# A change to a kernel

A Trainium2 kernel in Tile for eight cores. Each change is traced through the code before it is run; then its result is given, and at the end why.

## The inputs

From the reference program:

~~~python
D_MODEL = 1024
BATCH = 1
SEQ = 256
DEPTH = 1
CHUNK = 64
CONV_DIM = D_MODEL // 2
CONV_WIDTH = 3
ATTN_HEADS = 8
HEAD_DIM = 64
ATTN_DIM = ATTN_HEADS * HEAD_DIM
Q_BLOCK = 128
IN_SPLITS = (CONV_DIM, CONV_DIM, CONV_DIM, ATTN_DIM, ATTN_DIM, ATTN_DIM, ATTN_HEADS, D_MODEL, D_MODEL)
IN_COLS = sum(IN_SPLITS)
N_EXPERTS = 32
TOP_K = 4
D_FF = D_MODEL
SWIGLU_ALPHA = 1.702
SWIGLU_LIMIT = 7.0
ROUTE_BLOCK = 256
RMS_EPS = 1e-5
kernel_name = "hybrid_gated_conv_fox_moe_block"
_drawn_inputs = setup_float32
def setup_float32(seed: int = 0) -> dict:
    key = jax.random.key(0)
    ks = jax.random.split(key, 16)
    f32 = jnp.float32
    nrm = lambda k, shp, s: jax.random.normal(k, shp, f32) * s
    return {
        "x": nrm(ks[0], (BATCH, SEQ, D_MODEL), 1.0),
        "g_mix": 1.0 + nrm(ks[1], (D_MODEL,), 0.02),
        "w_in": nrm(ks[2], (D_MODEL, IN_COLS), D_MODEL ** -0.5),
        "conv_w": nrm(ks[3], (CONV_WIDTH, CONV_DIM), CONV_WIDTH ** -0.5),
        "b_f": 3.0 + nrm(ks[4], (ATTN_HEADS,), 0.5),
        "w_conv_o": nrm(ks[5], (CONV_DIM, D_MODEL), CONV_DIM ** -0.5),
        "w_attn_o": nrm(ks[6], (ATTN_DIM, D_MODEL), ATTN_DIM ** -0.5),
        "w_out": nrm(ks[7], (D_MODEL, D_MODEL), D_MODEL ** -0.5),
        "g_ffn": 1.0 + nrm(ks[8], (D_MODEL,), 0.02),
        "w_router": nrm(ks[9], (D_MODEL, N_EXPERTS), D_MODEL ** -0.5),
        "b_router": nrm(ks[10], (N_EXPERTS,), 0.01),
        "w_gate_up": nrm(ks[11], (N_EXPERTS, D_MODEL, 2 * D_FF), D_MODEL ** -0.5),
        "b_gate_up": nrm(ks[12], (N_EXPERTS, 2 * D_FF), 0.01),
        "w_down": nrm(ks[13], (N_EXPERTS, D_FF, D_MODEL), D_FF ** -0.5),
        "b_down": nrm(ks[14], (N_EXPERTS, D_MODEL), 0.01),
        "g_final": 1.0 + nrm(ks[15], (D_MODEL,), 0.02),
    }
def setup_float32(seed=0):
    import zlib
    import numpy as np
    out = dict(_drawn_inputs(seed))
    spreads = {}
    factors = {'b_gate_up': 8.0, 'b_down': 8.0, 'g_final': 2.861}
    for name, (base, spread) in spreads.items():
        noise = np.random.default_rng([zlib.crc32(name.encode()), seed]).standard_normal(out[name].shape)
        drawn = base * np.exp(spread * noise) if base else spread * noise
        out[name] = __import__('jax').numpy.asarray(drawn.astype(out[name].dtype))
    for name, factor in factors.items():
        out[name] = (out[name] * factor).astype(out[name].dtype)
    return out
def setup_inputs():
    return {k: jnp.asarray(v).astype(jnp.bfloat16) for k, v in setup_float32(0).items()}
~~~

## The kernel

This version passes the check below.

~~~python
import numpy as np
import ml_dtypes
import concourse.bass as bass
import concourse.tile as tile
from concourse import mybir
ALL = ("core_a", "core_b", "hbm")
F32 = mybir.dt.float32
BF = mybir.dt.bfloat16
U32 = mybir.dt.uint32
ALU = mybir.AluOpType
AF = mybir.ActivationFunctionType
AX = mybir.AxisListType
GROUPS = [list(range(8))]
D = 1024
S = 256
NE = 4
CAP = 64
BIG = 16384.0
def input_shard_spec():
    return {
        "conv_w": (None, ALL),
        "b_f": (ALL,),
        "w_conv_o": (None, ALL),
        "w_attn_o": (None, ALL),
        "w_out": (None, ALL),
        "w_router": (ALL, None),
        "w_gate_up": (ALL, None, None),
        "b_gate_up": (ALL, None),
        "w_down": (ALL, None, None),
        "b_down": (ALL, None),
    }
def _constants():
    p = np.arange(128)
    ident = np.eye(128, dtype=np.float32)
    mask = np.where(p[None, :] <= p[:, None], 0.0, -1e30)
    k = np.arange(256)
    nu = np.where(p[:, None] <= k[None, :], -1.0, 0.0)
    strict = np.where(p[:, None] < p[None, :], 1.0, 0.0)
    cbf = np.concatenate([ident, mask, nu, strict], axis=1).astype(ml_dtypes.bfloat16)
    blk = np.where(p[:, None] // 4 == p[None, :] // 4, 1.0 / D, 0.0)
    tab = np.zeros((8, 128, 204), np.float32)
    for r in range(8):
        tab[r, :, 0:128] = blk
        tab[r, :, 128:192] = np.arange(CAP) - BIG
        tab[r, :, 192:196] = 4 * r + np.arange(4)
        oh = ident[:, 16 * r : 16 * r + 16].astype(ml_dtypes.bfloat16)
        tab[r, :, 196:204] = np.ascontiguousarray(oh).view(np.float32)
    return cbf, tab
def kernel(tc, ins, outs):
    nc = tc.nc
    out = outs[0][:, :, :]
    ins = {k: a[tuple(slice(None) for _ in a.shape)] for k, a in ins.items()}
    v, s, g, pe, sy = nc.vector, nc.scalar, nc.gpsimd, nc.tensor, nc.sync
    cbf_np, tab_np = _constants()
    cbf_d = nc.inline_tensor(cbf_np, name="cbf")
    tab_d = nc.inline_tensor(tab_np, name="tab")
    x = ins["x"][0]
    w_in = ins["w_in"]
    SP = mybir.EngineType.SP
    with (
        tc.sbuf_pool(name="c", bufs=1) as c,
        tc.sbuf_pool(name="w", bufs=27) as wp,
        tc.sbuf_pool(name="t", bufs=2) as tp,
        tc.psum_pool(name="ps", bufs=4) as ps,
    ):
        pid = sy.partition_id()
        pid_g = g.partition_id()
        def t1(shape, dt, name):
            return c.tile(shape, dt, name=name)
        x_sb = t1([128, 2, D], BF, "x_sb")
        cbf = t1([128, 640], BF, "cbf_sb")
        bf_sb = t1([128, 1], BF, "bf_sb")
        vecs = t1([24, 128], BF, "vecs")
        wm = t1([128, 8, 648], BF, "wm")
        woc = t1([128, 8, 128], BF, "woc")
        wo = t1([128, 8, 128], BF, "wo")
        xs = t1([128, 2, 128], BF, "xs")
        wr = t1([128, 32], BF, "wr")
        br = t1([128, 32], BF, "br")
        tab = t1([128, 204], F32, "tab")
        bgu = t1([NE, 2048], BF, "bgu")
        bd = t1([NE, D], BF, "bd")
        gfin = t1([128, 256], BF, "gfin")
        ones = t1([128, 128], BF, "ones")
        nh = t1([128, 2], F32, "nh")
        up = t1([128, 258], F32, "up")
        sel = t1([128, 1032], BF, "sel")
        v.memset(vecs[:], 0.0)
        s.dma_start(out=vecs[0:8, :], in_=ins["g_mix"].rearrange("(k p) -> k p", p=128))
        s.dma_start(out=vecs[8:16, :], in_=ins["g_ffn"].rearrange("(k p) -> k p", p=128))
        g.dma_start(out=vecs[18:21, 64:128], in_=ins["conv_w"])
        g.dma_start(out=bf_sb[:], in_=ins["b_f"].partition_broadcast(128))
        g.dma_start(out=vecs[16:17, :], in_=ins["g_ffn"].rearrange("(k p) -> k p", p=128)[bass.ds(pid_g, 1), :])
        v.memset(ones[:], 1.0)
        v.memset(nh[:], -0.5)
        v.memset(up[64:128, 0:2], 0.0)
        v.memset(sel[:], 0.0)
        w3 = w_in.rearrange("(k p) n -> p k n", p=128)
        def win(dst, n, src, mult):
            sy.dma_start(out=wm[:, :, dst : dst + n], in_=w3[:, :, bass.ds(pid * mult + src, n)])
        gu_t, dn_t = [], []
        with tc.manual_schedule(engines={SP}):
            sy.dma_start(out=x_sb[:], in_=x.rearrange("(p t) d -> p t d", t=2))
            sy.dma_start(out=cbf[:], in_=cbf_d[:, :])
            win(640, 1, 3072, 1)
            win(576, 64, 2560, 64)
            win(0, 64, 1536, 64)
            win(64, 64, 512, 64)
            win(128, 64, 2048, 64)
            win(192, 64, 1024, 64)
            win(256, 64, 0, 64)
            win(320, 128, 3080, 128)
            win(448, 128, 4104, 128)
            sy.dma_start(out=woc[0:64], in_=ins["w_attn_o"].rearrange("(r p) n -> p r n", p=64))
            sy.dma_start(out=woc[64:128], in_=ins["w_conv_o"].rearrange("(r p) n -> p r n", p=64))
            sy.dma_start(out=wo[:], in_=ins["w_out"].rearrange("(k p) n -> p k n", p=128))
            sy.dma_start(
                out=xs[:], in_=x.rearrange("(p t) d -> p t d", t=2)[:, :, bass.ds(pid * 128, 128)]
            )
            sy.dma_start(out=wr[:], in_=ins["w_router"])
            hist = []
            def stream(shape, src):
                wt = wp.tile([128, 2048], BF, name="wt")
                n = shape[0] * shape[1]
                dst = wt[:, 0:n].rearrange("p (k n) -> p k n", k=shape[0])
                i = sy.dma_start(out=dst, in_=src.rearrange("(k p) n -> p k n", p=128))
                back = 3
                if len(hist) >= back:
                    tc.add_manual_dep(
                        i.ins,
                        hist[-back].ins.name,
                        mybir.DependencyInfo(mybir.DependencyClass.Sync, mybir.DependencyReason.DATA),
                        reason="few in flight",
                    )
                hist.append(i)
                return dst
            for e in range(NE):
                row = []
                for k in range(8):
                    row.append(stream((1, 2048), ins["w_gate_up"][e, k * 128 : (k + 1) * 128, :])[:, 0, :])
                gu_t.append(row)
                row = []
                for j in range(4):
                    d = stream((2, 1024), ins["w_down"][e, j * 256 : (j + 1) * 256, :])
                    row += [d[:, 0, :], d[:, 1, :]]
                dn_t.append(row)
        g.dma_start(out=br[:], in_=ins["b_router"].partition_broadcast(128))
        g.dma_start(out=tab[:], in_=tab_d[:, :, :].rearrange("r p e -> p r e")[:, bass.ds(pid_g, 1), :].rearrange("p r e -> p (r e)"))
        g.dma_start(out=bgu[:], in_=ins["b_gate_up"])
        g.dma_start(out=bd[:], in_=ins["b_down"])
        g.dma_start(
            out=gfin[:],
            in_=ins["g_final"].rearrange("(q c) -> q c", q=4).unsqueeze(0).to_broadcast([32, 4, 256]),
        )
        ident = cbf[:, 0:128]
        mask = cbf[:, 128:256]
        nu = cbf[:, 256:512]
        strict = cbf[:, 512:640]
        blk = tab[:, 0:128]
        iotam = tab[:, 128:192]
        ids = tab[:, 192:196]
        oh16 = tab[:, 196:204].bitcast(BF)
        def psa(shape, dt=F32):
            return ps.tile(shape, dt, tag="a", name="psa")
        def psb(shape, dt=F32):
            return ps.tile(shape, dt, tag="b", name="psb")
        junk = t1([128, D], BF, "junk")
        junk2 = t1([128, D], BF, "junk2")
        ssq = t1([128, 2], F32, "ssq")
        s.activation(ssq[:], nh[:], AF.Exp)
        s.activation(junk[:], x_sb[:, 0, :], AF.Square, accum_out=ssq[:, 0:1])
        v.tensor_tensor_reduce(junk2[:], x_sb[:, 1, :], x_sb[:, 1, :], 1.0, 0.0, ALU.mult, ALU.add, ssq[:, 1:2])
        rs1 = t1([128, 2], F32, "rs1")
        v.tensor_scalar(rs1[:], ssq[:], 1.0 / D, 1e-5, ALU.mult, ALU.add)
        g.tensor_tensor(rs1[:], rs1[:], nh[:, 0:rs1.shape[1]], ALU.pow)
        xn = t1([128, 2, D], BF, "xn")
        for t in range(2):
            v.tensor_scalar(xn[:, t, :], x_sb[:, t, :], rs1[:, t : t + 1], None, ALU.mult)
        vtp = psa([128, 24], BF)
        pe.transpose(vtp[:], vecs[:], ident[0:24, 0:24])
        vT = t1([128, 24], F32, "vT")
        v.tensor_copy(vT[:], vtp[:])
        gmf = vT[:, 0:8]
        gff = vT[:, 8:16]
        gfsf = vT[:, 16:17]
        bff = t1([128, 1], F32, "bff")[:]
        v.tensor_copy(bff, bf_sb[:])
        cwf = vT[:, 18:21]
        hT = t1([128, 8, 256], BF, "hT")
        for k2 in range(2):
            tr = psb([128, 4, 256], BF)
            for kk in range(4):
                for t in range(2):
                    k = k2 * 4 + kk
                    pe.transpose(tr[:, kk, t * 128 : (t + 1) * 128], xn[:, t, k * 128 : (k + 1) * 128], ident)
            for kk in range(4):
                k = k2 * 4 + kk
                ho = hT[:, k, :].rearrange("q (p t) -> q t p", t=2)
                hi = tr[:, kk, :].rearrange("q (t p) -> q t p", t=2)
                if kk % 2 == 0:
                    v.tensor_scalar(ho, hi, gmf[:, k : k + 1], None, ALU.mult)
                else:
                    s.activation(ho, hi, AF.Copy, scale=gmf[:, k : k + 1])
        vf = psb([128, 2, 65])
        for t in range(2):
            for k in range(8):
                pe.matmul(vf[:, t, :], hT[:, k, t * 128 : (t + 1) * 128], wm[:, k, 576:641], start=(k == 0), stop=(k == 7))
        def proj(c0):
            o = psa([128, 256])
            for k in range(8):
                pe.matmul(o[:], wm[:, k, c0 : c0 + 128], hT[:, k, :], start=(k == 0), stop=(k == 7))
            return o
        z = t1([128, 2], F32, "z")
        v.tensor_scalar(z[:], vf[:, :, 64], bff, None, ALU.add)
        az = t1([128, 2], F32, "az")
        v.scalar_tensor_tensor(az[:], z[:], -1.0, z[:], ALU.mult, ALU.max)
        ez = t1([128, 2], F32, "ez")
        s.activation(ez[:], az[:], AF.Exp, scale=-1.0)
        lz = t1([128, 2], F32, "lz")
        s.activation(lz[:], ez[:], AF.Ln, bias=1.0)
        lf = t1([128, 2], F32, "lf")
        v.scalar_tensor_tensor(lf[:], z[:], 0.0, lz[:], ALU.min, ALU.subtract)
        lf4 = t1([128, 4], BF, "lf4")
        v.tensor_copy(lf4[:, 0:2], lf[:])
        v.tensor_tensor(lf4[:, 2:4], lf[:], lf4[:, 0:2], ALU.subtract)
        lfb = t1([128, 4, 128], BF, "lfb")
        v.tensor_copy(lfb[:], lf4[:].unsqueeze(2).to_broadcast([128, 4, 128]))
        vsb = t1([128, 2, 64], BF, "vsb")
        v.tensor_copy(vsb[:], vf[:, :, 0:64])
        qcc = proj(0)
        kcx = proj(128)
        xcb = proj(192)
        qT = t1([64, 256], BF, "qT")
        kT = t1([64, 256], BF, "kT")
        s.activation(qT[:], qcc[0:64, :], AF.Copy, scale=0.125)
        s.activation(kT[:], kcx[0:64, :], AF.Copy)
        ccs = t1([128, 256], F32, "ccs")
        s.activation(ccs[64:128, :], qcc[64:128, :], AF.Copy)
        v.tensor_tensor(up[64:128, 2:258], ccs[64:128, :], kcx[64:128, :], ALU.mult)
        a0 = t1([128, 256], F32, "a0")
        a1 = t1([128, 256], F32, "a1")
        snd1 = t1([128, 256], BF, "snd1")
        v.tensor_scalar(a0[64:128, :], up[64:128, 0:256], cwf[64:128, 0:1], None, ALU.mult)
        v.scalar_tensor_tensor(a1[64:128, :], up[64:128, 1:257], cwf[64:128, 1:2], a0[64:128, :], ALU.mult, ALU.add)
        v.scalar_tensor_tensor(a0[64:128, :], up[64:128, 2:258], cwf[64:128, 2:3], a1[64:128, :], ALU.mult, ALU.add)
        v.tensor_tensor(snd1[64:128, :], a0[64:128, :], xcb[64:128, :], ALU.mult)
        pT0 = psb([128, 2, 128], BF)
        pT1 = psb([128, 128], BF)
        pn = []
        for qt in range(2):
            nk = 128 * (qt + 1)
            sc = psb([128, nk])
            pe.matmul(sc[:], qT[:, qt * 128 : qt * 128 + 128], kT[:, 0:nk], start=True, stop=False)
            for hl in range(2):
                pe.matmul(sc[:], lfb[:, 2 * hl, :], nu[:, 0:nk], start=False, stop=False)
                if qt == 1:
                    pe.matmul(sc[:, 128:256], lfb[:, 2 * hl + 1, :], nu[:, 0:128], start=False, stop=False)
            pe.matmul(sc[:, nk - 128 : nk], ident, mask, start=False, stop=True)
            nm = t1([128, 1], F32, f"nm{qt}")
            v.reduce_max(nm[:], sc[:], axis=AX.X, negate=True)
            pr = t1([128, nk], BF, f"pr{qt}")
            sm = t1([128, 1], F32, f"sm{qt}")
            s.activation(pr[:], sc[:], AF.Exp, bias=nm[:], accum_out=sm[:])
            v.reciprocal(sm[:], sm[:])
            pnq = t1([128, nk], BF, f"pn{qt}")
            v.tensor_scalar(pnq[:], pr[:], sm[:], None, ALU.mult)
            pn.append(pnq)
            pe.transpose(pT0[:, qt, :], pnq[:, 0:128], ident)
            if qt == 1:
                pe.transpose(pT1[:], pnq[:, 128:256], ident)
        pt0 = t1([128, 256], BF, "pt0")
        pt1 = t1([128, 128], BF, "pt1")
        v.tensor_copy(pt0[:], pT0[:].rearrange("p a b -> p (a b)"))
        s.activation(pt1[:], pT1[:], AF.Copy)
        oT = psb([64, 256])
        pe.matmul(oT[:], vsb[:, 0, :], pt0[:], start=True, stop=False)
        pe.matmul(oT[:, 128:256], vsb[:, 1, :], pt1[:], start=False, stop=True)
        v.tensor_copy(snd1[0:64, :], oT[:])
        def gather8(send, recv, pat, mode):
            with tc.collective(replica_groups=GROUPS, shared_outs=[recv], sems=1) as cc:
                (sem,) = cc.sems
                inc = cc.remote_dma_broadcast_einops(recv, send, remote_sem=sem, **{mode: pat})
                cc.wait_inc(sem, inc, acquire=[recv])
        rc1 = t1([128, 8, 256], BF, "rc1")
        gather8(snd1[:], rc1[:], "R p f -> S p R f", "repeat")
        gcp = proj(320)
        gap = proj(448)
        tg = t1([128, 2, 256], F32, "tg")
        s.activation(tg[:, 0, :], gcp[:], AF.Tanh, scale=0.5)
        s.activation(tg[:, 1, :], gap[:], AF.Tanh, scale=0.5)
        v.tensor_scalar(tg[:], tg[:], 0.5, 0.5, ALU.mult, ALU.add)
        yc = psa([128, 256])
        ya = psa([128, 256])
        for r in range(8):
            pe.matmul(ya[:], woc[0:64, r, :], rc1[0:64, r, :], start=(r == 0), stop=(r == 7))
        for r in range(8):
            pe.matmul(yc[:], woc[64:128, r, :], rc1[64:128, r, :], start=(r == 0), stop=(r == 7))
        m0 = t1([128, 256], F32, "m0")
        m1 = t1([128, 256], F32, "m1")
        snd2 = t1([128, 256], BF, "snd2")
        v.tensor_tensor(m1[:], tg[:, 1, :], ya[:], ALU.mult)
        v.tensor_tensor(m0[:], tg[:, 0, :], yc[:], ALU.mult)
        v.tensor_tensor(
            snd2[:].rearrange("q (t p) -> q p t", t=2),
            m0[:].rearrange("q (p t) -> q p t", t=2),
            m1[:].rearrange("q (p t) -> q p t", t=2),
            ALU.add,
        )
        rc2 = t1([128, 8, 256], BF, "rc2")
        gather8(snd2[:], rc2[:], "R p f -> S p R f", "repeat")
        x2T = psa([128, 256])
        for t in range(2):
            pe.matmul(x2T[:, t * 128 : t * 128 + 128], xs[:, t, :], ident, start=(t == 0), stop=False)
        for r in range(8):
            pe.matmul(x2T[:], wo[:, r, :], rc2[:, r, :], start=False, stop=(r == 7))
        x2 = psa([128, 2, 128])
        pe.matmul(x2[:], ident, xs[:], start=True, stop=False)
        for r in range(8):
            for t in range(2):
                pe.matmul(x2[:, t, :], rc2[:, r, t * 128 : t * 128 + 128], wo[:, r, :], start=False, stop=(r == 7 and t == 1))
        xf = t1([128, 256], F32, "xf")
        v.tensor_scalar(xf[:], x2T[:], gfsf, None, ALU.mult)
        xhi = t1([128, 256], BF, "xhi")
        v.tensor_copy(xhi[:], xf[:])
        xlo = t1([128, 256], BF, "xlo")
        v.tensor_tensor(xlo[:], xf[:], xhi[:], ALU.subtract)
        snd3 = t1([128, 194], F32, "snd3")
        snd3b = snd3[:].bitcast(BF)
        lgp = psb([128, 2, 32])
        for t in range(2):
            pe.matmul(lgp[:, t, :], xhi[:, t * 128 : t * 128 + 128], wr[:], start=True, stop=False)
            pe.matmul(lgp[:, t, :], xlo[:, t * 128 : t * 128 + 128], wr[:], start=False, stop=True)
        for t in range(2):
            s.activation(junk[:, 0:128], x2[:, t, :], AF.Square, accum_out=snd3[:, 192 + t : 193 + t])
        s.activation(snd3b[:, 0:256], x2[:].rearrange("p a b -> p (a b)"), AF.Copy)
        v.tensor_copy(snd3[:, 128:192], lgp[:].rearrange("p a b -> p (a b)"))
        rc3 = t1([128, 8, 194], F32, "rc3")
        gather8(snd3[:], rc3[:], "R p f -> S p R f", "repeat")
        xg = rc3[:].rearrange("p r f -> p (r f)").bitcast(BF).rearrange("p (r f) -> p r f", r=8)
        lg = t1([128, 66], F32, "lg")
        v.tensor_reduce(lg[:], rc3[:, :, 128:194].rearrange("p r f -> p f r"), AX.X, ALU.add)
        rst = t1([128, 2], F32, "rst")
        v.tensor_scalar(rst[:], lg[:, 64:66], 1.0 / D, 1e-5, ALU.mult, ALU.add)
        g.tensor_tensor(rst[:], rst[:], nh[:, 0:rst.shape[1]], ALU.pow)
        brf = t1([128, 32], F32, "brf")
        v.tensor_copy(brf[:], br[:])
        logit = t1([128, 2, 32], F32, "logit")
        v8 = t1([128, 2, 8], F32, "v8")
        i8 = t1([128, 2, 8], U32, "i8")
        for t in range(2):
            v.scalar_tensor_tensor(logit[:, t, :], lg[:, t * 32 : t * 32 + 32], rst[:, t : t + 1], brf[:], ALU.mult, ALU.add)
            v.max(v8[:, t, :], logit[:, t, :])
            v.max_index(i8[:, t, :], v8[:, t, :], logit[:, t, :])
        i4 = t1([128, 2, 4], F32, "i4")
        v.tensor_copy(i4[:], i8[:, :, 0:4])
        eq = t1([128, 2, NE, 4], F32, "eq")
        for t in range(2):
            v.tensor_tensor(
                eq[:, t],
                i4[:, t, :].unsqueeze(1).to_broadcast([128, NE, 4]),
                ids.unsqueeze(2).to_broadcast([128, NE, 4]),
                ALU.is_equal,
            )
        mk = t1([128, 2, NE], F32, "mk")
        v.tensor_reduce(mk[:], eq[:], AX.X, ALU.add)
        mkb = t1([128, 2, NE], BF, "mkb")
        v.tensor_copy(mkb[:], mk[:])
        pos = psb([128, 2, NE])
        pe.matmul(pos[:, 0, :], strict, mkb[:, 0, :], start=True, stop=True)
        pe.matmul(pos[:, 1, :], ones[:], mkb[:, 0, :], start=True, stop=False)
        pe.matmul(pos[:, 1, :], strict, mkb[:, 1, :], start=False, stop=True)
        posm = t1([128, 2, NE], F32, "posm")
        v.scalar_tensor_tensor(posm[:], mk[:], -BIG, pos[:], ALU.mult, ALU.add)
        og = t1([128, 2, NE, CAP], BF, "og")
        for t in range(2):
            for e in range(NE):
                v.tensor_scalar(og[:, t, e, :], iotam, posm[:, t, e : e + 1], rst[:, t : t + 1], ALU.is_equal, ALU.mult)
        xe = hT
        for k2 in range(4):
            gp = psa([128, 2, NE * CAP])
            for kk in range(2):
                k = 2 * k2 + kk
                for t in range(2):
                    pe.matmul(
                        gp[:, kk, :],
                        xg[:, k, t * 128 : t * 128 + 128],
                        og[:, t].rearrange("p e j -> p (e j)"),
                        start=(t == 0),
                        stop=(t == 1),
                    )
            for kk in range(2):
                k = 2 * k2 + kk
                if kk == 0:
                    v.tensor_scalar(xe[:, k, :], gp[:, kk, :], gff[:, k : k + 1], None, ALU.mult)
                else:
                    s.activation(xe[:, k, :], gp[:, kk, :], AF.Copy, scale=gff[:, k : k + 1])
        nv = t1([128, 2], F32, "nv")
        v.tensor_scalar(nv[:], v8[:, :, 0], -1.0, None, ALU.mult)
        e4 = t1([128, 2, 4], F32, "e4")
        es = t1([128, 2], F32, "es")
        for t in range(2):
            s.activation(e4[:, t, :], v8[:, t, 0:4], AF.Exp, bias=nv[:, t : t + 1], accum_out=es[:, t : t + 1])
        v.reciprocal(es[:], es[:])
        gt = t1([128, 2, NE], F32, "gt")
        gte = t1([128, 2, NE, 4], F32, "gte")
        for t in range(2):
            v.scalar_tensor_tensor(
                gte[:, t],
                eq[:, t],
                es[:, t : t + 1],
                e4[:, t, :].unsqueeze(1).to_broadcast([128, NE, 4]),
                ALU.mult,
                ALU.mult,
            )
        v.tensor_reduce(gt[:], gte[:], AX.X, ALU.add)
        gtb = t1([128, 2, NE], BF, "gtb")
        v.tensor_copy(gtb[:], gt[:])
        gth = t1([128, 2, NE], F32, "gth")
        v.tensor_scalar(gth[:], gt[:], 0.5, None, ALU.mult)
        pg = t1([128, 2, NE, CAP], BF, "pg")
        for t in range(2):
            for e in range(NE):
                v.tensor_scalar(pg[:, t, e, :], iotam, posm[:, t, e : e + 1], gth[:, t, e : e + 1], ALU.is_equal, ALU.mult)
        gTp = psa([NE, 2, 128], BF)
        for t in range(2):
            pe.transpose(gTp[:, t, :], gtb[:, t, :], ident)
        gT = t1([NE, 2, 128], BF, "gT")
        s.activation(gT[:], gTp[:], AF.Copy)
        sT = t1([CAP, NE, 2, 128], BF, "sT")
        sTp = psa([CAP, NE, 2, 128], BF)
        for e in range(NE):
            for t in range(2):
                pe.transpose(sTp[:, e, t, :], pg[:, t, e, :], ident)
        s.activation(sT[:], sTp[:], AF.Copy)
        comb = [[psb([128, 512]) for h in range(2)] for t in range(2)]
        for t in range(2):
            for h in range(2):
                pe.matmul(comb[t][h][:], gT[:, t, :], bd[:, h * 512 : h * 512 + 512], start=True, stop=False, skip_group_check=True)
        for e in range(NE):
            pg_ = psa([128, 8, CAP])
            pu_ = psa([128, 8, CAP])
            for h, o in ((0, pg_), (1, pu_)):
                for m in range(8):
                    pe.matmul(
                        o[:, m, :],
                        bgu[:, h * 1024 + m * 128 : h * 1024 + m * 128 + 128],
                        ident[0:NE, e : e + 1].to_broadcast([NE, CAP]),
                        start=(m == 0),
                        stop=False,
                        skip_group_check=True,
                    )
            for k in range(8):
                for h, o in ((0, pg_), (1, pu_)):
                    for m in range(8):
                        pe.matmul(
                            o[:, m, :],
                            gu_t[e][k][:, h * 1024 + m * 128 : h * 1024 + m * 128 + 128],
                            xe[:, k, e * CAP : (e + 1) * CAP],
                            start=False,
                            stop=(k == 7 and m == 7),
                            skip_group_check=True,
                        )
            gg = tp.tile([128, 8, CAP], F32, name="gg")
            th = tp.tile([128, 8, CAP], F32, name="th")
            uu = tp.tile([128, 8, CAP], F32, name="uu")
            act = tp.tile([128, 8, CAP], BF, name="act")
            v.tensor_scalar(gg[:], pg_[:], 7.0, None, ALU.min)
            s.activation(th[:], gg[:], AF.Tanh, scale=0.851)
            v.tensor_scalar(uu[:], pu_[:], 7.0, -7.0, ALU.min, ALU.max)
            v.scalar_tensor_tensor(uu[:], uu[:], 1.0, gg[:], ALU.add, ALU.mult)
            v.scalar_tensor_tensor(act[:], th[:], 1.0, uu[:], ALU.add, ALU.mult)
            y = tp.tile([CAP, D], BF, name="y")
            yp = [psa([CAP, 512]) for h in range(2)]
            for k in range(8):
                for h in range(2):
                    pe.matmul(yp[h][:], act[:, k, :], dn_t[e][k][:, h * 512 : h * 512 + 512], start=(k == 0), stop=(k == 7))
            v.tensor_copy(y[:, 0:512], yp[0][:])
            s.activation(y[:, 512:1024], yp[1][:], AF.Copy)
            for h in range(2):
                for t in range(2):
                    pe.matmul(
                        comb[t][h][:], sT[:, e, t, :], y[:, h * 512 : h * 512 + 512], start=False, stop=(e == NE - 1), skip_group_check=True
                    )
        snd4 = x_sb[:].rearrange("p t (q c) -> p (t q) c", q=4)
        for h in range(2):
            for t in range(2):
                dst = snd4[:, t * 4 + h * 2 : t * 4 + h * 2 + 2, :].rearrange("p a b -> p (a b)")
                if t == 0:
                    v.tensor_copy(dst, comb[t][h][:])
                else:
                    s.activation(dst, comb[t][h][:], AF.Copy)
        rc4 = xn[:].rearrange("p t (q c) -> p (t q) c", q=4)
        gather8(snd4, rc4, "R (S p) g c -> S (p g) R c", "rearrange")
        v.tensor_copy(
            sel[:].rearrange("p (g x) -> p g x", x=129)[:, :, 0:128:8], oh16.unsqueeze(1).to_broadcast([128, 8, 16])
        )
        red = psa([128, 256])
        for gi in range(8):
            t, q = gi // 4, gi % 4
            pe.matmul(
                red[:].rearrange("p (r c) -> p r c", r=2),
                sel[:, gi * 128 : gi * 128 + 128],
                xg[:, 2 * q : 2 * q + 2, t * 128 : t * 128 + 128],
                start=(gi == 0),
                stop=False,
                skip_group_check=True,
            )
        for r in range(8):
            pe.matmul(red[:], ident, rc4[:, r, :], start=False, stop=(r == 7), skip_group_check=True)
        fs = t1([128, 1], F32, "fs")
        s.activation(junk[:, 0:256], red[:], AF.Square, accum_out=fs[:])
        rp = psa([128, 1])
        pe.matmul(rp[:], blk, fs[:], start=True, stop=True)
        rf = t1([128, 1], F32, "rf")
        v.tensor_scalar(rf[:], rp[:], 1e-5, None, ALU.add)
        g.tensor_tensor(rf[:], rf[:], nh[:, 0:rf.shape[1]], ALU.pow)
        snd5 = t1([128, 256], BF, "snd5")
        v.scalar_tensor_tensor(snd5[:], red[:], rf[:], gfin[:], ALU.mult, ALU.mult)
        rc5 = rc1
        gather8(snd5[:], rc5[:], "R p f -> S p R f", "repeat")
        sy.dma_start(out=out[0].rearrange("(s p t) (q c) -> (p t q) s c", t=2, s=8, q=4), in_=rc5[:])
~~~

## The check

Each version is built for the chip and then run in the instruction-level simulator with its race detector on. The run must end, and the outputs must be finite and agree with the reference within bounds. A version can fail by a data race, a semaphore race, a deadlock, NaN or inf, wrong values, a read of memory that it has not written, or a refusal by the build. The simulator fills memory that was never written with NaN and refuses most reads of bytes that still belong to an earlier tile. Tile gives a tile its slot at its first write; tiles of one tag take their slots in the order in which the code first writes them, while other ready work may be reordered; a deadlock over slots is found when the kernel is built.

## Change 1, to the kernel above

~~~diff
--- before.py
+++ after.py
@@ -36,7 +36,10 @@
     k = np.arange(256)
     nu = np.where(p[:, None] <= k[None, :], -1.0, 0.0)
     strict = np.where(p[:, None] < p[None, :], 1.0, 0.0)
-    cbf = np.concatenate([ident, mask, nu, strict], axis=1).astype(ml_dtypes.bfloat16)
+    hh, pp, tt, qq = p // 64, (p % 64) // 4, (p // 2) % 2, p % 2
+    perm = np.zeros((128, 128), np.float32)
+    perm[p, pp * 8 + tt * 4 + hh * 2 + qq] = 1.0
+    cbf = np.concatenate([ident, mask, nu, strict, perm], axis=1).astype(ml_dtypes.bfloat16)
     blk = np.where(p[:, None] // 4 == p[None, :] // 4, 1.0 / D, 0.0)
     tab = np.zeros((8, 128, 204), np.float32)
     for r in range(8):
@@ -68,7 +71,7 @@
         def t1(shape, dt, name):
             return c.tile(shape, dt, name=name)
         x_sb = t1([128, 2, D], BF, "x_sb")
-        cbf = t1([128, 640], BF, "cbf_sb")
+        cbf = t1([128, 768], BF, "cbf_sb")
         bf_sb = t1([128, 1], BF, "bf_sb")
         vecs = t1([24, 128], BF, "vecs")
         wm = t1([128, 8, 648], BF, "wm")
@@ -78,7 +81,7 @@
         wr = t1([128, 32], BF, "wr")
         br = t1([128, 32], BF, "br")
         tab = t1([128, 204], F32, "tab")
-        bgu = t1([NE, 2048], BF, "bgu")
+        bgu = t1([64, 128], BF, "bgu")
         bd = t1([NE, D], BF, "bd")
         gfin = t1([128, 256], BF, "gfin")
         ones = t1([128, 128], BF, "ones")
@@ -98,7 +101,6 @@
         w3 = w_in.rearrange("(k p) n -> p k n", p=128)
         def win(dst, n, src, mult):
             sy.dma_start(out=wm[:, :, dst : dst + n], in_=w3[:, :, bass.ds(pid * mult + src, n)])
-        gu_t, dn_t = [], []
         with tc.manual_schedule(engines={SP}):
             sy.dma_start(out=x_sb[:], in_=x.rearrange("(p t) d -> p t d", t=2))
             sy.dma_start(out=cbf[:], in_=cbf_d[:, :])
@@ -134,19 +136,32 @@
                     )
                 hist.append(i)
                 return dst
+            def load_gu(e):
+                gu_t[e] = [stream((1, 2048), ins["w_gate_up"][e, k * 128 : (k + 1) * 128, :])[:, 0, :] for k in range(8)]
+            def load_dn(e):
+                row = {}
+                if e < NE - 1:
+                    for j in range(4):
+                        d = stream((2, 1024), ins["w_down"][e, j * 256 : (j + 1) * 256, :])
+                        for i in range(2):
+                            for h in range(2):
+                                row[2 * j + i, h] = d[:, i, h * 512 : h * 512 + 512]
+                else:
+                    for h in range(2):
+                        for k0, n in ((0, 4), (4, 2), (6, 2)):
+                            d = stream((n, 512), ins["w_down"][e, k0 * 128 : (k0 + n) * 128, h * 512 : h * 512 + 512])
+                            for i in range(n):
+                                row[k0 + i, h] = d[:, i, :]
+                dn_t[e] = row
+            gu_t, dn_t = {}, {}
+            load_gu(0)
             for e in range(NE):
-                row = []
-                for k in range(8):
-                    row.append(stream((1, 2048), ins["w_gate_up"][e, k * 128 : (k + 1) * 128, :])[:, 0, :])
-                gu_t.append(row)
-                row = []
-                for j in range(4):
-                    d = stream((2, 1024), ins["w_down"][e, j * 256 : (j + 1) * 256, :])
-                    row += [d[:, 0, :], d[:, 1, :]]
-                dn_t.append(row)
+                if e + 1 < NE:
+                    load_gu(e + 1)
+                load_dn(e)
         g.dma_start(out=br[:], in_=ins["b_router"].partition_broadcast(128))
         g.dma_start(out=tab[:], in_=tab_d[:, :, :].rearrange("r p e -> p r e")[:, bass.ds(pid_g, 1), :].rearrange("p r e -> p (r e)"))
-        g.dma_start(out=bgu[:], in_=ins["b_gate_up"])
+        g.dma_start(out=bgu[:], in_=ins["b_gate_up"].rearrange("e (m p) -> (e m) p", p=128))
         g.dma_start(out=bd[:], in_=ins["b_down"])
         g.dma_start(
             out=gfin[:],
@@ -156,6 +171,7 @@
         mask = cbf[:, 128:256]
         nu = cbf[:, 256:512]
         strict = cbf[:, 512:640]
+        perm = cbf[:, 640:768]
         blk = tab[:, 0:128]
         iotam = tab[:, 128:192]
         ids = tab[:, 192:196]
@@ -426,29 +442,28 @@
             pe.transpose(gTp[:, t, :], gtb[:, t, :], ident)
         gT = t1([NE, 2, 128], BF, "gT")
         s.activation(gT[:], gTp[:], AF.Copy)
-        sT = t1([CAP, NE, 2, 128], BF, "sT")
-        sTp = psa([CAP, NE, 2, 128], BF)
-        for e in range(NE):
+        sT = t1([128, 2, 2, 128], BF, "sT")
+        sTp = psa([128, 2, 2, 128], BF)
+        for e2 in range(2):
             for t in range(2):
-                pe.transpose(sTp[:, e, t, :], pg[:, t, e, :], ident)
+                pe.transpose(sTp[:, e2, t, :], pg[:, t, 2 * e2 : 2 * e2 + 2, :].rearrange("p e j -> p (e j)"), ident)
         s.activation(sT[:], sTp[:], AF.Copy)
         comb = [[psb([128, 512]) for h in range(2)] for t in range(2)]
         for t in range(2):
             for h in range(2):
                 pe.matmul(comb[t][h][:], gT[:, t, :], bd[:, h * 512 : h * 512 + 512], start=True, stop=False, skip_group_check=True)
-        for e in range(NE):
+        def gate_up(e):
             pg_ = psa([128, 8, CAP])
             pu_ = psa([128, 8, CAP])
             for h, o in ((0, pg_), (1, pu_)):
-                for m in range(8):
-                    pe.matmul(
-                        o[:, m, :],
-                        bgu[:, h * 1024 + m * 128 : h * 1024 + m * 128 + 128],
-                        ident[0:NE, e : e + 1].to_broadcast([NE, CAP]),
-                        start=(m == 0),
-                        stop=False,
-                        skip_group_check=True,
-                    )
+                pe.matmul(
+                    o[:],
+                    bgu[:],
+                    ident[0:64, e * 16 + h * 8 : e * 16 + h * 8 + 8].unsqueeze(2).to_broadcast([64, 8, CAP]),
+                    start=True,
+                    stop=False,
+                    skip_group_check=True,
+                )
             for k in range(8):
                 for h, o in ((0, pg_), (1, pu_)):
                     for m in range(8):
@@ -469,44 +484,73 @@
             v.tensor_scalar(uu[:], pu_[:], 7.0, -7.0, ALU.min, ALU.max)
             v.scalar_tensor_tensor(uu[:], uu[:], 1.0, gg[:], ALU.add, ALU.mult)
             v.scalar_tensor_tensor(act[:], th[:], 1.0, uu[:], ALU.add, ALU.mult)
-            y = tp.tile([CAP, D], BF, name="y")
-            yp = [psa([CAP, 512]) for h in range(2)]
+            return act
+        ys = {}
+        def down(e, act, h):
+            if (e // 2, h) not in ys:
+                ys[e // 2, h] = tp.tile([128, 512], BF, name=f"y{h}")
+            y = ys[e // 2, h]
+            r = slice((e % 2) * 64, (e % 2) * 64 + 64)
+            yp = psa([128, 512])
             for k in range(8):
-                for h in range(2):
-                    pe.matmul(yp[h][:], act[:, k, :], dn_t[e][k][:, h * 512 : h * 512 + 512], start=(k == 0), stop=(k == 7))
-            v.tensor_copy(y[:, 0:512], yp[0][:])
-            s.activation(y[:, 512:1024], yp[1][:], AF.Copy)
-            for h in range(2):
-                for t in range(2):
-                    pe.matmul(
-                        comb[t][h][:], sT[:, e, t, :], y[:, h * 512 : h * 512 + 512], start=False, stop=(e == NE - 1), skip_group_check=True
-                    )
-        snd4 = x_sb[:].rearrange("p t (q c) -> p (t q) c", q=4)
-        for h in range(2):
+                pe.matmul(yp[r, :], act[:, k, :], dn_t[e][k, h], start=(k == 0), stop=(k == 7))
+            if h == 0:
+                v.tensor_copy(y[r, :], yp[r, :])
+            else:
+                s.activation(y[r, :], yp[r, :], AF.Copy)
+        def combine(e2, h):
             for t in range(2):
-                dst = snd4[:, t * 4 + h * 2 : t * 4 + h * 2 + 2, :].rearrange("p a b -> p (a b)")
+                pe.matmul(comb[t][h][:], sT[:, e2, t, :], ys[e2, h][:], start=False, stop=(e2 == 1), skip_group_check=True)
+        snd4 = x_sb[:].rearrange("p h (g c) -> p (h g) c", g=4)
+        rc4 = xn[:].rearrange("p t (q c) -> p (t q) c", q=4)
+        def send_half(h):
+            for t in range(2):
+                dst = snd4[:, h * 4 + t * 2 : h * 4 + t * 2 + 2, :].rearrange("p a b -> p (a b)")
                 if t == 0:
                     v.tensor_copy(dst, comb[t][h][:])
                 else:
                     s.activation(dst, comb[t][h][:], AF.Copy)
-        rc4 = xn[:].rearrange("p t (q c) -> p (t q) c", q=4)
-        gather8(snd4, rc4, "R (S p) g c -> S (p g) R c", "rearrange")
+            gather8(snd4[:, h * 4 : h * 4 + 4, :], rc4[h * 64 : h * 64 + 64], "R (S p) g c -> S (p g) R c", "rearrange")
+        def fold(h):
+            for r in range(8):
+                pe.matmul(
+                    red[:], perm[h * 64 : h * 64 + 64, :], rc4[h * 64 : h * 64 + 64, r, :], start=False, stop=(h == 1 and r == 7), skip_group_check=True
+                )
         v.tensor_copy(
             sel[:].rearrange("p (g x) -> p g x", x=129)[:, :, 0:128:8], oh16.unsqueeze(1).to_broadcast([128, 8, 16])
         )
-        red = psa([128, 256])
-        for gi in range(8):
-            t, q = gi // 4, gi % 4
-            pe.matmul(
-                red[:].rearrange("p (r c) -> p r c", r=2),
-                sel[:, gi * 128 : gi * 128 + 128],
-                xg[:, 2 * q : 2 * q + 2, t * 128 : t * 128 + 128],
-                start=(gi == 0),
-                stop=False,
-                skip_group_check=True,
-            )
-        for r in range(8):
-            pe.matmul(red[:], ident, rc4[:, r, :], start=False, stop=(r == 7), skip_group_check=True)
+        with tc.manual_schedule(engines={mybir.EngineType.PE}):
+            act = {0: gate_up(0)}
+            act[1] = gate_up(1)
+            for h in range(2):
+                down(0, act[0], h)
+            act[2] = gate_up(2)
+            for h in range(2):
+                down(1, act[1], h)
+            act[3] = gate_up(3)
+            for h in range(2):
+                combine(0, h)
+            for h in range(2):
+                down(2, act[2], h)
+            red = psa([128, 256])
+            for gi in range(8):
+                t, q = gi // 4, gi % 4
+                pe.matmul(
+                    red[:].rearrange("p (r c) -> p r c", r=2),
+                    sel[:, gi * 128 : gi * 128 + 128],
+                    xg[:, 2 * q : 2 * q + 2, t * 128 : t * 128 + 128],
+                    start=(gi == 0),
+                    stop=False,
+                    skip_group_check=True,
+                )
+            down(3, act[3], 0)
+            combine(1, 0)
+            send_half(0)
+            down(3, act[3], 1)
+            combine(1, 1)
+            send_half(1)
+            fold(0)
+            fold(1)
         fs = t1([128, 1], F32, "fs")
         s.activation(junk[:, 0:256], red[:], AF.Square, accum_out=fs[:])
         rp = psa([128, 1])
~~~

### Trace

1. The hunks in order.
- `_constants`: adds `perm`, 128x128, as a fifth block of `cbf`; the SBUF tile widens from 640 to 768 columns.
- `bgu`: `[NE, 2048]` becomes `[64, 128]`, loaded through `"e (m p) -> (e m) p"`.
- Streams: `load_gu`, `load_dn`, with order gu0, gu1, dn0, gu2, dn1, gu3, dn2, dn3. `dn3` is cut into six tiles of tag `wt`.
- `sT`/`sTp`: `[64, 4, 2, 128]` becomes `[128, 2, 2, 128]`, with expert pairs on partitions.
- `gate_up(e)`: one bias matmul per bank instead of eight.
- `down(e, act, h)`: `yp` is one `psa` tile, rows 0-63 or 64-127; `y0`/`y1` are tags of pool `t`.
- `combine`, `send_half`, `fold`: the fourth gather becomes two halves, and `red` collects both through `perm`.
- A PE `manual_schedule` block fixes the order of these matmuls.

2. Space. `cbf` grows by 256 bytes per partition; `bgu` shrinks from 4096 to 256; `sT` shrinks from 2048 to 1024; `y` goes from 2 x 2048 to 2 x 1024 + 2 x 1024. Usage falls.

3. Bias operand: are rows and columns right? Row `e*16 + m'` of `bgu` holds b_gate_up[e, m'*128 : m'*128+128]. The moving operand is `ident[0:64, e * 16 + h * 8 : e * 16 + h * 8 + 8]` broadcast to `[64, 8, CAP]`, 512 columns. For e=0, h=0 it picks rows 0-7; for e=2, h=1 rows 40-47; for e=3, h=1 rows 56-63. Then o[p, m, j] = bgu[row m, p], as before. `start=True` covers the whole 2 KiB bank, and the k matmuls accumulate with `start=False`.

4. Could the stream order deadlock on 27 slots? Tiles 0-7 are gu0, 8-15 gu1, 16-19 dn0, 20-27 gu2, 28-31 dn1, 32-39 gu3, 40-43 dn2, 44-49 dn3. Tile 27 (gu2, k=7) needs tile 0, freed by `gate_up(0)`. Tiles 32-39 need 5-12, freed by gates 0 and 1. Tiles 40-43 need 13-16, the last freed by `down(0, ., .)`. Tiles 44-49 need 17-22, freed by `down(0)` and `gate_up(2)`. PE order is gate 0, gate 1, down 0, gate 2, down 1, gate 3, so every releaser precedes its consumer. No cycle. The dependency on the third stream back always points backwards.

5. `load_dn(3)` shapes: (4, 512) fills 2048 columns, (2, 512) fills 1024; source rows `k0*128 : (k0+n)*128`, columns `h*512` onward. Keys (0..7, h) are all set, and `dn_t[e][k, h]` reads them. For e=0, `row[2*j+i, h]` slices 512 of 1024. Every key has its writer.

6. Slots of tag "a" (four banks). gate 0 takes two and gate 1 two; `down(0,0)` takes one freed by the DVE reads `gg` and `uu` of gate 0. The DVE writer of `act[2]` needs `act[0]` free (bufs=2), and both `down(0, ...)` calls precede `gate_up(2)` on PE. `act[3]` likewise follows `down(1, ...)`. `red` takes one bank before `down(3,0)` and keeps it; the two remaining `yp` tiles use others. `comb` holds all four of tag "b", and nothing after it asks for more. No deadlock.

7. `down` with odd e: is output at partitions 64-127 legal? `act[:, k, :]` has 64 columns and K=128; the output starts at partition 64. The Trainium skill on TensorE says the output's start partition is the column tile, at 0/32/64/96. Even and odd experts use different `yp` tiles. `y[r, :]` is copied lane to lane. `ys[0, h]` is filled by experts 0 and 1 before `combine(0, h)`, and `ys[1, h]` by 2 and 3 before `combine(1, h)`. No row is unwritten.

8. `combine`: `sTp[:, e2, t, :]` transposes `pg[:, t, 2*e2 : 2*e2+2, :]` as (e j), so partition 64*(e%2)+j matches `y`'s row. K=128 sums both experts. Values agree.

9. The half gathers: do layouts agree? `snd4` places comb[t][h] at chunks h*4+t*2 and the next. The receive pattern gives partition p*4+g in the half, with g = t*2+qq. `perm` maps that to pp*8+tt*4+hh*2+qq; the old index was p*8+t*4+q with q = 2h+qq. For h=1, pp=15, t=1, qq=1: 120+4+2+1 = 127. It matches the `(p t q)` order of `gfin` and the output. The 64 receive rows are (16 p)(4 g). All of `rc4` is written before it is read; `send_half(1)` writes the other half of `x_sb` than gather 0 sends. `fold(0)` waits on gather 0, whose data comes from matmuls earlier on PE; no cycle.

10. `fold`: which parts of the array write `red`? The lines are `pe.matmul(red[:], perm[h * 64 : h * 64 + 64, :], rc4[h * 64 : h * 64 + 64, r, :], start=False, ...)`. For h=0, r=0..7 the operands start at partition 0 with K=64: row tile 0. For h=1, r=0..7 they start at partition 64: row tile 64. Both write all 128 partitions and the 256 columns of `red`, one bank. Does anything order the last `fold(0)` matmul before the first of `fold(1)`?

11. In program order they are neighbours: `fold(0)` r=7, then `fold(1)` r=0. `manual_schedule` fixes issue order only. `fold(1)` also waits for gather 1, which depends on `down(3, ., 1)` and `send_half(1)`, never on `fold(0)`. When both halves have arrived, that wait holds nothing. The Trainium skill on PSUM says different row tiles cannot access the same bank at once, that software must synchronise them, and that two such TensorE writes raise `PSUM_COLLISION` or give silently wrong sums. It also says matmuls of distinct row groups run concurrently, a few ns apart.

12. Does completion in program order close it? It states that starts and ends are monotone, yet the spans of distinct row tiles overlap. With N=256 the second streams into `red` while the first still does. Nor does the automatic tracking close it: two TensorE instructions in one bank get queue order alone, which is enough except across row tiles. No engine reads `red` between the folds, so no semaphore chain falls between them.

13. Neighbouring cases. `ya` uses rows 0-63 and `yc` rows 64-127, but each has its own `psa` tile. The `sel` matmuls use K=128, the whole array, so `fold(0)` after them is not a second row tile of the same mode. The bias matmul has K=64 at row 0, then K=128. Only `fold` puts row tiles 0 and 64 of one mode in one `psa` tile.

14. Weighing. Layouts, slots, values and stream order close. What remains is the unordered pair `fold(0)` r=7 and `fold(1)` r=0 in the bank of `red`: a PSUM bank conflict that no wait separates. Whether they overlap depends on the arrival of half 1, but the missing order holds on every schedule. The forecast is a race report on `red`; the chief doubt is whether the detector models row tiles.

Verdict before the run: it fails with a data race (chance of passing: 27 in 100).

### Result

The version failed with a data race.

~~~text
concourse.bass_interp.WorkerRaceCondition: Worker process crashed during simulation: 2 (exit code 1), 3 (exit code 1), 4 (exit code 1), 5 (exit code 1), 6 (exit code 1), 7 (exit code 1), 8 (exit code 1)
Worker 2 raised bass_rust.PsumBankConflict: PSUM bank conflict (core 1): PE WRITE(psa_1278) and the earlier PE WRITE(psa_1278) both use PSUM bank 3, partitions 0-31, and nothing orders them: the earlier instruction is PE instruction #1544 and engine PE is only synchronized with PE instructions through #1528. PSUM collision: two Tensor Engine matmuls from different row tiles (stationary operands at SBUF partitions 0 and 64, tiling mode 64x128) write the same PSUM bank quadrant (partitions 0-127 and 0-127) without ordering. The PE array runs different row tiles of one tiling mode concurrently; o [cut]
Prior Instruction I-1330 :  PE Matmult out=[dt.float32@psa_1278_set:[[256, 128], [1, 256]]] in=[dt.bfloat16@xn_271_set+1792:[[2048, 64], [1, 256]], dt.bfloat16@cbf_sb_111_set+640:[[768, 64], [1, 128]]] start_tensor_calc=False stop_tensor_calc=False tile_size=(64, 128) tile_position=(0, 0) ldweights=False  layer=timed_kernel
Current Instruction I-1331 :  PE Matmult wait:S[DMAHOSTGEN1_88]>=48 out=[dt.float32@psa_1278_set:[[256, 128], [1, 256]]] in=[dt.bfloat16@xn_271_set+131072:[[2048, 64], [1, 256]], dt.bfloat16@cbf_sb_111_set+49792:[[768, 64], [1, 128]]] start_tensor_calc=False stop_tensor_calc=False tile_size=(64, 128) tile_position=(64, 0) ldweights=False  layer=timed_kernel
Prior Instruction Traceback:
File "kernel.py", line 552, in kernel
fold(0)
File "kernel.py", line 516, in fold
pe.matmul(
E
~~~

## Trying a fix

Steps 10 to 12 found it: I-1330 is `fold(0)` r=7 at row tile 0, I-1331 `fold(1)` r=0 at row tile 64, both writing psa_1278 (`red`) in bank 3. One K=128 fold over both halves leaves no second row tile and needs no extra order.

~~~diff
--- before.py
+++ after.py
@@ -512,9 +512,7 @@
                     s.activation(dst, comb[t][h][:], AF.Copy)
             gather8(snd4[:, h * 4 : h * 4 + 4, :], rc4[h * 64 : h * 64 + 64], "R (S p) g c -> S (p g) R c", "rearrange")
-        def fold(h):
+        def fold():
             for r in range(8):
-                pe.matmul(
-                    red[:], perm[h * 64 : h * 64 + 64, :], rc4[h * 64 : h * 64 + 64, r, :], start=False, stop=(h == 1 and r == 7), skip_group_check=True
-                )
+                pe.matmul(red[:], perm, rc4[:, r, :], start=False, stop=(r == 7), skip_group_check=True)
         v.tensor_copy(
             sel[:].rearrange("p (g x) -> p g x", x=129)[:, :, 0:128:8], oh16.unsqueeze(1).to_broadcast([128, 8, 16])
@@ -550,6 +548,5 @@
             combine(1, 1)
             send_half(1)
-            fold(0)
-            fold(1)
+            fold()
         fs = t1([128, 1], F32, "fs")
         s.activation(junk[:, 0:256], red[:], AF.Square, accum_out=fs[:])
~~~

Eight matmuls with K=128 use the whole array, as the `sel` matmuls before them do, so `red` meets one row tile only. The sum over 128 rows equals the two 64-row sums. Each fold matmul now waits for both gathers, already sent earlier in PE order, so no cycle arises. No space is added. The remaining risk is a fault in the later lines, such as a wrong value that the race hid. Chance of passing: 90 in 100.

The patched version passed the check.

The run confirms that one K=128 fold over both halves ends the conflict and keeps the outputs within bounds; the patched version was not run on a chip. The patch cures the fault, since `red` no longer meets two row tiles. It keeps both half gathers and gives up folding half 0 before half 1 has arrived.

## Why change 1 failed

The deciding rule stands in both the message and the Trainium skill on PSUM: matmuls from different row tiles of one tiling mode may not write one bank quadrant unordered. The message adds that the PE array runs such row tiles concurrently. Before the change, `ident` with K=128 used the whole array. A chip could be harmed too: the skill measures two such writes as error 1004 at four or more fp32 columns per matmul, and these write 256. The overlap needs half 1 to have arrived.

The trace in hindsight. The forecast was right. Steps 10 to 12 decided it. Step 6 stands: `red` is still to be read after both remaining `yp` tiles, so it keeps its bank of tag "a" and they must take others. Step 11 is false in one attribution: that matmuls of distinct row groups run concurrently, a few ns apart, stands on the TensorE page and not on the PSUM page that its "It also says" refers to; the finding is unchanged. The result settles the doubt of step 14 whether the detector models row tiles: it does. The failing run stopped before it could test steps 3, 5, 8 and 9 on layout; the patched version keeps those layouts, and its passing outputs bear them out.

To carry over. When a change makes matmuls take operands at different start partitions with fewer than 128 rows, check that matmuls from different row tiles of one tiling mode never write one PSUM bank quadrant without a wait or an explicit drain between them, since TensorE issue order does not separate them.
